# A change to a kernel

A Trainium2 kernel in raw Bass. Each change is traced through the code before it is run; then its result is given, and at the end why.

## The inputs

From the reference program:

~~~python
D_MODEL = 2048
BATCH = 1
SEQ = 256
DEPTH = 1
D_RNN = 2048
RNN_HEADS = 16
RNN_BLOCK = D_RNN // RNN_HEADS
CONV_WIDTH = 4
LRU_C = 8.0
MLA_HEADS = 16
Q_LORA = 512
KV_LORA = 512
QK_NOPE = 128
QK_ROPE = 64
V_HEAD = 128
ROPE_THETA = 10000.0
Q_BLOCK = 128
PEER_HEADS = 8
N_KEYS = 128
N_EXPERTS = N_KEYS * N_KEYS
D_KEY = 256
PEER_TOPK = 16
PEER_CHUNK = 128
DN_ALPHA = (2.0 * DEPTH) ** 0.25
DN_BETA = (8.0 * DEPTH) ** -0.25
LN_EPS = 1e-5
RMS_EPS = 1e-6
IN_WIDTHS = (D_RNN, D_RNN, Q_LORA, KV_LORA, QK_ROPE, D_MODEL, D_MODEL)
IN_COLS = sum(IN_WIDTHS)
IN_SPLITS = tuple(int(v) for v in np.cumsum(IN_WIDTHS)[:-1])
kernel_name = "hybrid_rglru_mla_peer_deepnorm_adaln"
~~~

The reference program's inputs, by name, type and shape:

~~~text
x: float32 [1, 256, 2048]
c: float32 [1, 2048]
positions: int32 [1, 256]
w_ada: float32 [1, 2048, 12288]
b_ada: float32 [1, 12288]
w_in: float32 [1, 2048, 9280]
conv_w: float32 [1, 4, 2048]
conv_b: float32 [1, 2048]
w_rg_a: float32 [1, 16, 128, 128]
b_rg_a: float32 [1, 2048]
w_rg_x: float32 [1, 16, 128, 128]
b_rg_x: float32 [1, 2048]
rg_lambda: float32 [1, 2048]
w_rnn_out: float32 [1, 2048, 2048]
q_norm_g: float32 [1, 512]
w_uq: float32 [1, 512, 3072]
kv_norm_g: float32 [1, 512]
w_ukv: float32 [1, 512, 4096]
w_mla_out: float32 [1, 2048, 2048]
w_o: float32 [1, 2048, 2048]
ln1_g: float32 [1, 2048]
ln1_b: float32 [1, 2048]
peer_wq: float32 [1, 2048, 2048]
peer_keys: float32 [1, 2, 128, 128]
peer_u: float32 [1, 16384, 2048]
peer_v: float32 [1, 16384, 2048]
ln2_g: float32 [1, 2048]
ln2_b: float32 [1, 2048]
~~~

## The kernel

This version passes the check below. Parts that the changes do not touch are left out, as marked.

~~~python
import math
from contextlib import ExitStack
import numpy as np
import concourse.bass as bass
from concourse import mybir
F32 = mybir.dt.float32
F32R = mybir.dt.float32r
U32 = mybir.dt.uint32
I32 = mybir.dt.int32
ALU = mybir.AluOpType
ACT = mybir.ActivationFunctionType
AX_X = mybir.AxisListType.X
P = 128
D = 2048
S = 256
NT = S // P
KT = D // P
# ... lines 18 to 22 left out
PH, NK, TOPK = 8, 128, 16
# ... lines 24 to 27 left out
GELU_C, GELU_S = 0.044715, 2.0 * math.sqrt(2.0 / math.pi)
# ... lines 29 to 33 left out
UNIT = 2048
RING = 4
B_QC, B_KVC, B_XR, B_G, B_G2, B_RNN, B_MLA, B_O, B_WQ, B_END = 0, 1, 2, 10, 12, 18, 22, 26, 30, 34
# ... lines 37 to 39 left out
GROUP = 4
FRONT, ARENA = 20480, 32520
K_ID, K_MASK, K_ROT, K_IOTA, K_INVF, K_ONES, K_END = 0, 128, 512, 640, 656, 657, 785
# ... lines 43 to 66 left out
def layouts(a):
    w_in, w_ada = a["w_in"][0], a["w_ada"][0]
    first = w_ada[:, :2 * D].reshape(2, RING, 2, P, 2, 4, 512).transpose(5, 0, 1, 3, 2, 4, 6)
# ... lines 70 to 74 left out
    out = {
# ... lines 76 to 81 left out
        "w_uqr": uq[:, :, :, NOPE:].transpose(1, 0, 2, 3).reshape(P, LT * HEADS * ROPE),
        "w_uq_h": uq[:, :, :, :NOPE].transpose(2, 1, 0, 3).reshape(HEADS * P, LT * NOPE),
        "w_uk_h": ukv[:, :, :, :NOPE].transpose(2, 1, 0, 3).reshape(HEADS * P, LT * NOPE),
        "w_uv_p": ukv[:, :, :, NOPE:].reshape(LT, P, HEADS // 2, 2 * VH).transpose(2, 1, 0, 3).reshape(HEADS // 2 * P, LT * 2 * VH),
        "w_rg": gates.transpose(1, 0, 3, 2, 4).reshape(4 * 2 * P, 4 * P),
        "keysT": a["peer_keys"][0].transpose(2, 0, 1).reshape(P, 2 * NK),
# ... lines 88 to 95 stand in the diff
    def __init__(self, eng, sem):
        self.eng, self.sem, self.base, self.n = eng, sem, 0, 0
    def do(self, ins):
        ins.then_inc(self.sem, 1)
        self.n += 1
        return ins
    def wait(self):
        self.eng.wait_ge(self.sem, self.base + self.n)
    def enter(self, i, first, per):
        self.kept, self.per = self.base + self.n, per
        self.base, self.n = i * per + (self.kept - first * per), 0
    def leave(self, rounds):
        assert self.n == self.per, (self.n, self.per)
        self.base, self.n = self.kept + rounds * self.per, 0
def build(nc, t, out):
    with ExitStack() as ctx:
        def sem(name):
            return ctx.enter_context(nc.semaphore(name))
        with nc.sbuf_tensor("front", [P, FRONT], F32) as front, nc.sbuf_tensor("arena", [P, ARENA], F32) as arena:
# ... lines 115 to 118 left out
        ps = ctx.enter_context(nc.psum_tensor("ps", [P, 8, 512], F32))
        R_RING, R_MODS, R_PADA = 0, 8192, 16384
        R_HT, R_WORK, R_HG, R_G, R_OT, R_SM = 0, 4096, 14336, 18432, 26624, 30720
        def at(off, n):
            return arena[:, off:off + n]
        def infront(off, n):
            return front[:, off:off + n]
# ... lines 126 to 128 left out
        def small(n):
            sm[0] += n
            assert sm[0] <= ARENA
            return sm[0] - n
        ring = [infront(R_RING + UNIT * s, UNIT) for s in range(RING)]
        ring3 = [r.rearrange("p (t c) -> p t c", t=4) for r in ring]
        mods = [infront(R_MODS + D * i, D) for i in range(4)]
        pada = [infront(R_PADA + D * i, D) for i in range(2)]
# ... lines 137 to 142 left out
        ident = cst[:, K_ID:K_ID + P]
# ... lines 144 to 160 left out
        o_bn = [small(24) for _ in range(NT)]
        bn6 = [at3(o, 4, 6) for o in o_bn]
        mv2, rstd2 = (at3(small(2 * NT), NT, 2) for _ in range(2))
        shift2 = at(small(NT), NT)
        mv, rstd, shift = ([v[:, T, :] for T in range(NT)] for v in (mv2, rstd2, shift2.unsqueeze(2)))
        zraw = at(small(8), 8)
# ... lines 167 to 173 stand in the diff
        qcT, kvT = at3(W, LT, S), at3(W + 1024, LT, S)
        cosT, sinT, krT = (at(W + o, S) for o in (2048, 2304, 2560))
        qkn = [at(W + 2816 + 2 * S * i, 2 * S) for i in range(2)]
        uqr = at3(R_G, LT, HEADS * ROPE)
        o_qr, o_qrs = R_G + 4096, R_G + 6144
        vv = [at3(R_OT + S * h, NT, VH) for h in range(HEADS)]
# ... lines 180 to 207 left out
        h2 = [at(W + 2 * D + D * i, D) for i in range(NT)]
# ... lines 209 to 215 left out
        tops, topi, topf = tk_at(2 * TOPK), tk_at(2 * TOPK).bitcast(U32), tk_at(2 * TOPK)
# ... lines 217 to 226 left out
            return fresh[:, 3072:4096], (split["hg"][:, 3072:4096] if i < 26 else fresh[:, 0:1024])
        def by_tile(part):
            return part.rearrange("p (k s) -> p k s", k=KT)
# ... lines 230 to 236 stand in the diff
        ln1 = [at(R_HG, D), at(R_HG + D, D)]
        ln2 = [at(R_G + 2 * D, D), at(R_OT, D)]
        ln_t = at(R_OT + D, D)
        norm_rows = arena[0:4, R_G + 2 * D:R_G + 3 * D]
        zeros = colA
# ... lines 242 to 248 stand in the diff
        in_ring = [sem(f"in_ring{i}") for i in range(RING)]
        in_head = [sem(f"in_head{i}") for i in range(2)]
# ... lines 251 to 258 left out
        in_ada = [sem(f"in_ada{i}") for i in range(3)]
        in_ada2 = [sem(f"in_ada2_{i}") for i in range(4)]
# ... lines 261 to 269 stand in the diff
        acc_ok, modc_done, hT_ok = (sem(n) for n in ("acc_ok", "modc_done", "hT_ok"))
        unit_used, out_act, out_dve = (sem(n) for n in ("unit_used", "out_act", "out_dve"))
# ... lines 272 to 278 left out
        mod_done, mod_ok, mix_ok, mix_t, mix_hi = (sem(n) for n in ("mod_done", "mod_ok", "mix_ok", "mix_t", "mix_hi"))
        var_ok, std1_ok, h2T_done, h2T_out = (sem(n) for n in ("var_ok", "std1_ok", "h2T_done", "h2T_out"))
        sc_done, sc_out, stage_ok, best_ok, gexp_ok, topk_ok, zero_ok = (sem(n) for n in (
            "sc_done", "sc_out", "stage_ok", "best_ok", "gexp_ok", "topk_ok", "zero_ok"))
        shift_ok, norm_ok, norm1_ok = sem("shift_ok"), sem("norm_ok"), sem("norm1_ok")
        decay_ok = sem("decay_ok")
# ... lines 285 to 290 stand in the diff
            return ps[:, 2 * (b % 2):2 * (b % 2) + 2, :]
        @block.sync
        def _(sp):
            sp.dma_start(at(o_par, P + 24 + 6 * KT), t["par"]).then_inc(in_par, 16)
            def ada(j, i, first):
                for s in range(RING):
                    if not first:
                        sp.wait_ge(ada_used, i * 8 + (16 * j + 2 * (s - 3)))
                    sp.dma_start(ring[s], t["ada_first"][bass.ds(i * (RING * P) + (8 * j + s) * P, P), :]).then_inc(in_ring[s], 16)
# ... lines 300 to 303 left out
            for j in range(4):
                if j == 0:
                    ada(0, 0, True)
                    sp.dma_start(at(R_HT, KT * S), t["xT"]).then_inc(in_xT, 16)
                with sp.Fori(1 if j == 0 else 0, 2) as i:
                    ada(j, i, False)
                for c, b in enumerate((B_QC, B_KVC, B_XR)):
                    if j >= 2:
                        sp.wait_ge(unit_used, 3 * j - 5 + c)
# ... lines 313 to 318 left out
            def units(w, g, b):
                for s in range(RING):
                    sp.wait_ge(unit_used, b * RING + (s - 3))
                    sp.dma_start(ring[s], t[w][bass.ds(g * (RING * P) + s * P, P), :]).then_inc(in_ring[s], 16)
            sp.dma_start(at(R_G, LT * HEADS * ROPE), t["w_uqr"]).then_inc(in_uqr, 16)
            sp.wait_ge(ada_used, 2 * ADA_UNITS)
            for s in range(RING):
                sp.dma_start(ring[s][:, 0:1024], half_unit(1, s)).then_inc(in_ring[s], 16)
# ... lines 327 to 335 left out
            def unit_load(b, s):
                sp.wait_ge(unit_used, 4 * b + s - 3)
                sp.dma_start(ring[s], input_unit(b, s)).then_inc(in_ring[s], 16)
# ... lines 339 to 368 left out
            sp.dma_start(at3(W, NT, D), t["x"][0].rearrange("(t p) c -> p t c", p=P)).then_inc(in_x2, 16)
# ... lines 370 to 372 left out
            sp.wait_ge(unit_used, 4 * (B_RNN + 4))
            for i, n in enumerate(("ln1_g", "ln1_b")):
                sp.dma_start(ln1[i], bass.AP(t[n].tensor, t[n].offset, [[0, P], [1, D]])).then_inc(in_ln1, 16)
            with sp.Fori(0, 4) as g:
                units("w_o_u", g, g + B_O)
            def query_weights(u, landed):
                sp.dma_start(wslot[u], t["peer_wq_u"][u * P:(u + 1) * P, :]).then_inc(landed, 16)
            sp.wait_ge(slo_ok, 16)
            query_weights(9, in_wq[9])
            for s in range(RING):
                sp.wait_ge(unit_used, 4 * B_WQ + s - 3)
# ... lines 384 to 390 left out
            sp.wait_ge(unit_used, 4 * B_WQ + 5)
            query_weights(15, in_wq[15])
            for s in range(RING):
                sp.wait_ge(unit_used, 4 * B_WQ + s + 6)
# ... lines 395 to 402 left out
            sp.wait_ge(in_out, 64 * NT)
        @block.gpsimd
        def _(pool):
# ... lines 406 to 420 left out
            for e in range(TOPK):
                s = first_u[e]
                if e == 0:
                    pool.wait_ge(topk_ok, 1)
                elif s == 2 and e < 4:
                    pool.wait_ge(dots_done, 2 * GROUP)
                elif s in first_u[:e]:
# ... lines 428 to 504 stand in the diff
                return pe.matmul(o, l, r, start=start, stop=stop, skip_group_check=True, **k)
            pe.wait_ge(in_cst, 16)
            def unit(b, s):
                o = psblock(b).rearrange("p b (h c) -> p (b h) c", h=2)
                pe.wait_ge(in_ring[s], 16 * (b + SLOT_BASE))
                w = ring[s][:, 0:1024].rearrange("p (t c) -> p t c", t=4)
# ... lines 511 to 514 left out
                last.then_inc(unit_used, 1)
# ... lines 516 to 529 left out
            def early_unit(j, c):
# ... lines 531 to 537 left out
                last.then_inc(unit_used, 1)
# ... lines 539 to 553 left out
            mm(ps[:, 4, 0:S], cst[:, K_ROT:K_ROT + P], krraw, True, True).then_inc(krot_done, 1)
# ... lines 555 to 641 left out
            def head_unit(b, s):
# ... lines 643 to 649 left out
                for k in range(4):
# ... lines 651 to 656 left out
                    for T in range(NT if b >= B_G else 0):
                        rows, ot = slice(T * P, (T + 1) * P), psblock(b)[:, T, :]
# ... lines 659 to 689 left out
            def split_blocks(b0, src, evac, ready, first=0, rounds=2, between=None, behind=None):
                hi, lo = by_tile(src[0]), by_tile(src[1])
                with pe.Fori(first, rounds) as g:
                    for k2 in range(2):
# ... lines 694 to 697 left out
                        for s in range(RING):
# ... lines 699 to 702 left out
                            for k in range(4):
                                kt = 4 * s + k
                                start, end = kt == 0, kt == KT - 1
                                for T in range(NT):
                                    rows = slice(T * P, (T + 1) * P)
# ... lines 708 to 713 left out
            def modulation(ch):
                pe.wait_ge(col_ok, 6 if ch == 3 else 5)
                if ch:
                    pe.wait_ge(mod_ok, ch)
                for kt in range(KT):
                    last = mm(ps[:, 4 + kt // 4, kt % 4 * P:(kt % 4 + 1) * P],
                              arena[:, o_mod + (2 + ch) * KT + kt:o_mod + (2 + ch) * KT + kt + 1].to_broadcast([P, P]), ident, True, True)
                last.then_inc(mod_done, 1)
# ... lines 722 to 725 left out
            def branch_blocks(first, rounds, between=None):
                split_blocks(B_G2, S_HT, lambda g, k: pe.wait_ge(out_act, g * 2 + (B_G2 + k - 1)),
                             first=first, rounds=rounds, between=between, ready=lambda s: pe.wait_ge(slo_ok, s + 1))
            def attended_blocks(first, rounds, behind):
                split_blocks(B_MLA, S_OT, lambda g, k: pe.wait_ge(out_dve, g * 2 + (5 + k)),
                             first=first, rounds=rounds, ready=lambda s: pe.wait_ge(slo_ok, 12), behind=behind)
            def output_blocks(first, rounds, behind=None):
                split_blocks(B_O, S_MIX, lambda g, k: pe.wait_ge(out_dve, g * 2 + (9 + k)),
                             first=first, rounds=rounds, ready=lambda s: pe.wait_ge(slo_ok, 12 + s + 1), behind=behind)
# ... lines 735 to 780 left out
            def query_unit(u, half=(0, 1, 2, 3), depth=(0, 1, 2, 3)):
# ... lines 782 to 787 left out
                else:
                    pe.wait_ge(in_ring[s], 16 * (B_WQ + SLOT_BASE))
# ... lines 790 to 802 left out
            def first_half(m, s):
                if m == 0:
                    pe.wait_ge(in_ring[s], 16 * (B_WQ + SLOT_BASE))
# ... lines 806 to 810 left out
            def first_scores(m):
                pe.wait_ge(*((half_ok, 1) if m == 0 else (out_act, B_RNN + 1)))
                mm(ps[:, 2 + m, 0:P], qT[0][:, m, 0:P], keysT[:, m, :], True, True).then_inc(score0_done, 1)
# ... lines 814 to 842 left out
            query_unit(0, (2, 3)).then_inc(unit_used, 1)
            for s in range(1, RING):
                query_unit(s, (2, 3)).then_inc(unit_used, 1)
            for b in range(1, 4):
                pe.wait_ge(*((stage_ok, 2) if b == 1 else (out_act, B_RNN + b)))
                for s in range(RING):
                    query_unit(RING * b + s).then_inc(unit_used, 1)
                    if s == 0:
# ... lines 851 to 872 stand in the diff
                for j in range(4):
                    last = mm(ps[:, j, :], ident[0:4, n:n + 1].to_broadcast([4, P]), norm_rows[:, j * 512:(j + 1) * 512], True, True)
                last.then_inc(rows_ok, 1)
            pe.wait_ge(zero_ok, 1)
            for T in range(NT):
                pe.wait_ge(*((out_act, B_RNN + 5) if T == 0 else (mod_ok, 4)))
# ... lines 879 to 885 stand in the diff
                    for n in range(4):
                        products(PH + n, T)
                        row_broadcast(n)
                with pe.Fori(1 if T == 0 else PH + 4, (T + 1) * PH - 1) as H:
                    products(H, T)
                if T == 0:
                    products(PH - 1, T, end=True)
# ... lines 893 to 900 stand in the diff
            A = act.activation
            act.dma_start(cst, t["cst"]).then_inc(in_cst, 16)
            pos = t["positions"]
            act.dma_start(pt[0].bitcast(I32), bass.AP(pos.tensor, pos.offset, [[0, P], [1, S]])).then_inc(in_pos, 16)
            act.wait_ge(in_par, 16)
            A(sigc, colB[:, 0:16], ACT.Sigmoid).then_inc(sigc_ok, 1)
            act.wait_ge(y_need, 1)
            A(lt[1], lt[0], ACT.Exp, scale=-1.0).then_inc(y_ok, 1)
            act.wait_ge(r_ok, 1)
            A(pt[3], pt[2], ACT.Sin).then_inc(sin_ok, 1)
            A(pt[4], pt[2], ACT.Sin, scale=0.5).then_inc(sin_ok, 1)
            def latent(b, off, bank):
                act.wait_ge(unit_used, 10 + b)
                A(at(off, 1024), ps[:, bank:bank + 2, :].rearrange("p b c -> p (b c)"), ACT.Copy).then_inc(out_act, 1)
# ... lines 915 to 917 left out
            A(krraw, ps[:, 4, 0:S], ACT.Copy).then_inc(kr_out, 1)
            def channels_out(b, off, func=ACT.Copy):
                act.wait_ge(unit_used, 4 * (b + 1))
# ... lines 921 to 924 left out
            for i in range(2):
                act.wait_ge(ssq_done, i + 1)
                A(rs2[i], ps[:, 6 + i, 0:S], ACT.Sqrt, bias=eps_rms, scale=1.0 / RANK).then_inc(std_ok, 1)
            act.wait_ge(hT_ok, KT)
            A(S_HT[0], at(S_HT[2], KT * S), ACT.Copy).then_inc(shi_ok, 1)
            for g in range(4):
                act.wait_ge(q_done, g + 1)
                A(at(o_qr + 512 * g, 512), ps[:, 4 + g, :], ACT.Copy).then_inc(q_out, 1)
            def head_weight(i):
# ... lines 934 to 937 left out
                else:
                    act.wait_ge(unit_used, 4 * b + s - 1 if i > 1 else 4 * B_XR + 5)
# ... lines 940 to 945 left out
                A(wh[1], ring[s][:, 1024:2048], ACT.Copy).then_inc(whi_ok, 1)
            head_weight(0)
            head_weight(1)
            act.wait_ge(unit_used, 4 * (B_XR + 2))
            A(infront(GR + 512, 512), ps[:, 3, :], ACT.Copy).then_inc(out_act, 1)
            def output(h):
                act.wait_ge(h_o, h + 1)
                A(at(R_OT + S * h, S), ps[:, 7, S:2 * S], ACT.Copy).then_inc(h_oout, 1)
            def probabilities(h):
# ... lines 955 to 957 left out
                A(at(W + 4736, 3 * P), ps[:, 6, 0:3 * P], ACT.Copy).then_inc(h_tout, 1)
            def gate_out(g, k):
# ... lines 960 to 963 left out
                act.sem_inc(gates_out, 1)
            def recurrence(g):
# ... lines 966 to 975 left out
                A(at(GT, 1024), at(GT, 1024), ACT.Sigmoid, scale=GELU_S).then_inc(gelu_ok, 1)
                act.wait_ge(tanh_ok, g + 1)
                A(infront(TP, 1024), infront(TP, 1024), ACT.Sqrt).then_inc(sqrt_ok, 1)
                if g == 3:
                    act.wait_ge(unit_used, 4 * B_SPLIT + 26)
# ... lines 981 to 983 left out
            for h in range(HEADS):
# ... lines 985 to 991 left out
                A(qkn[h % 2], ps[:, 4, :], ACT.Copy).then_inc(h_qkout, 1)
                act.wait_ge(h_v, h + 1)
                A(at3(R_OT + S * (h - h % 2), 2, S)[:, :, h % 2 * VH:(h % 2 + 1) * VH], ps[:, 7, 0:2 * VH].rearrange("p (a c) -> p a c", a=2), ACT.Copy).then_inc(h_vout, 1)
# ... lines 995 to 1005 left out
                A(sc[:, P:3 * P], sc[:, P:3 * P], ACT.Exp, bias=snm[:, 1:2], scale=SM_SCALE, accum_out=ssum[:, 1:2]).then_inc(h_exp, 1)
# ... lines 1007 to 1015 left out
            def high(src):
                A(src[0], at(src[2], KT * S), ACT.Copy).then_inc(shi_ok, 1)
            def weight(g, b, s):
                act.wait_ge(in_ring[s], g * 32 + 16 * (b + SLOT_BASE))
                act.wait_ge(unit_used, g * 8 + (4 * b + s - 1))
                A(whi[s % 2], ring[s], ACT.Copy).then_inc(whi_ok, 1)
# ... lines 1022 to 1036 left out
            def branch_gate(g, b):
                k = b % 2
                act.wait_ge(unit_used, g * 8 + 4 * (b + 1))
                if b == B_G2:
                    act.wait_ge(mod_used, 4 * KT)
                A(arena[:, bass.ds(g * 2048 + (R_G + 2048 + 1024 * k), 1024)],
                  ps[:, 2 * k:2 * k + 2, :].rearrange("p b c -> p (b c)"), ACT.Sigmoid).then_inc(out_act, 1)
            act.wait_ge(wlo_ok, 4 * (B_G2 - B_SPLIT) + 2)
# ... lines 1045 to 1051 stand in the diff
            modulation(1)
            def mixed_high(j):
                act.wait_ge(mix_t, j + 1)
                A(split["w1"][:, 1024 * j:1024 * (j + 1)], ps[:, 4 + 2 * (j % 2):6 + 2 * (j % 2), :].rearrange("p b c -> p (b c)"), ACT.Copy).then_inc(mix_hi, 1)
# ... lines 1056 to 1074 left out
            def norm(T, c, n):
                act.wait_ge(shift_ok, n)
                x = x1[T][:, 512 * c:512 * (c + 1)]
                A(x, x, ACT.Identity, bias=shift[T], scale=rstd[T][:, 1:2]).then_inc(norm_ok, 1)
# ... lines 1079 to 1090 left out
            def stage_scores(H, ahead):
                A(stage, arena[:, bass.ds(H * (2 * NK) + (R_OT + ahead * 2 * NK), 2 * NK)], ACT.Copy).then_inc(stage_ok, 1)
            def gate_exp(H, ahead):
                act.wait_ge(best_ok, H + (ahead + 1))
                A(gexp, best, ACT.Exp, bias=negbest, accum_out=gsum).then_inc(gexp_ok, 1)
            def query(b):
                k = b % 2
                act.wait_ge(unit_used, 4 * (B_WQ + b + 1))
                if b >= 2:
                    act.wait_ge(sc_done, b - 1)
                A(at(R_G + KT * S + 1024 * k, 1024), ps[:, 2 * k:2 * k + 2, :].rearrange("p b c -> p (b c)"), ACT.Copy).then_inc(out_act, 1)
            def scores_out(b):
# ... lines 1103 to 1110 stand in the diff
                for i in range(GROUP):
                    last = A(arena[:, bass.ds(H * TOPK + (o_gate + n * GROUP + i), 1)], zs[:, c0 + i:c0 + i + 1], ACT.Copy, scale=zg[:, c0 + i:c0 + i + 1])
                last.then_inc(a_ok, 1)
            def diagonals(H, q):
                act.wait_ge(a_ok, H * (TOPK // GROUP) + (q + 3))
# ... lines 1116 to 1122 stand in the diff
                return A(qT[0][:, m, 0:P], ps[:, m, 0:P], ACT.Copy)
            def first_stage(m):
                act.wait_ge(score0_done, m + 1)
                A(stage[:, m * NK:(m + 1) * NK], ps[:, 2 + m, 0:NK], ACT.Copy).then_inc(stage_ok, 1)
# ... lines 1127 to 1137 left out
            A(qT[0][:, 0:2, P:2 * P], ps[:, 0, :].rearrange("p (m s) -> p m s", m=2)[:, :, P:2 * P], ACT.Copy).then_inc(half_ok, 1)
            gate_exp(0, 0)
            act.sem_inc(a_ok, 2)
            act.wait_ge(unit_used, 4 * (B_WQ + 1))
            A(at(R_G + KT * S + 512, 512), ps[:, 1, :], ACT.Copy).then_inc(out_act, 1)
            scores_out(0)
# ... lines 1144 to 1182 stand in the diff
                A(rstd[T][:, 0:1], mv[T][:, 1:2], ACT.Sqrt, bias=eps_ln).then_inc(std1_ok, 1)
            last = NT * PH - 1
# ... lines 1185 to 1218 stand in the diff
            me = Chain(dve, dve_s)
            V = dve
            TT, TS, STT = V.tensor_tensor, V.tensor_scalar, V.scalar_tensor_tensor
            me.do(V.memset(eps_rms, RMS_EPS))
            me.do(V.memset(eps_ln, LN_EPS))
# ... lines 1224 to 1229 left out
            def softplus():
# ... lines 1231 to 1234 left out
                dve.sem_inc(y_need, 1)
# ... lines 1236 to 1256 left out
            def angles():
# ... lines 1258 to 1267 left out
                c1 = 6.28125
# ... lines 1269 to 1277 left out
                dve.sem_inc(r_ok, 1)
# ... lines 1279 to 1515 left out
            def last_rows(g, i):
                dve.wait_ge(in_ada2[i % 4], g * 32 + (3 * 64 + 16 * (i // 4 + 1)))
                dve.wait_ge(mod_used, g * 8 + (7 * KT + i))
                STT(last_part, ada_raw2[i % 4], cact[:, bass.ds(g * 8 + i, 1)], last_part, ALU.mult, ALU.add).then_inc(mod_used, 1)
# ... lines 1520 to 1569 left out
            def joined_affine(g, i):
                if i == 1:
                    mixed_low(3)
                if i == 2:
                    dve.wait_ge(in_ln1, 32)
                    dve.wait_ge(mod_ok, 3)
# ... lines 1576 to 1599 left out
            def last_stats(T):
# ... lines 1601 to 1605 left out
                V.bn_aggr(mv[T], bn6[T][:, :, :]).then_inc(var_ok, 1)
            def last_scale(T):
# ... lines 1608 to 1610 left out
                TS(shift[T], mv[T][:, 0:1], rstd[T][:, 1:2], -1.0, ALU.mult, ALU.mult).then_inc(shift_ok, 1)
            dve.wait_ge(unit_used, 4 * B_WQ)
# ... lines 1613 to 1615 left out
            dve.sem_inc(out_dve, 1)
# ... lines 1617 to 1621 left out
            for c in range(2):
                dve.wait_ge(h2T_done, c + 1)
                for a in range(4):
                    kt = 4 * c + a
                    last = TS(hT[:, kt, 0:P], ps[:, 4 + c, a * P:(a + 1) * P], g_col[:, kt:kt + 1], b_col[:, kt:kt + 1], ALU.mult, ALU.add)
                last.then_inc(h2T_out, 1)
            for c in range(4):
                xs = x1[1][:, 512 * c:512 * (c + 1)]
# ... lines 1630 to 1636 stand in the diff
            pairs = [(cand.rearrange("p a b -> p (a b)"), best, bestj)]
            def hold():
                me.wait()
                dve.sem_inc(dve_gate, 1)
# ... lines 1641 to 1655 left out
            def top_halves(H):
                if isinstance(H, int) and H == 0:
                    for a in range(2):
                        dve.wait_ge(stage_ok, a + 1)
                        dve.sem_inc(dve_gate, 1)
                        top16(halves[a:a + 1])
                else:
# ... lines 1663 to 1673 stand in the diff
            def experts(H):
                me.wait()
                me.do(TS(ranki[:, 0:TOPK], bestj, 4, None, ALU.logical_shift_right))
                me.do(TS(ranki[:, TOPK:], bestj, 15, None, ALU.bitwise_and))
                me.wait()
                me.do(V.tensor_copy(rankf, ranki))
# ... lines 1680 to 1688 left out
                STT(arena[:, bass.ds(H * TOPK + o_idx, TOPK)].bitcast(U32), keyf[:, 0:TOPK], float(NK), keyf[:, TOPK:], ALU.mult, ALU.add
                    ).then_inc(topk_ok, 1)
# ... lines 1691 to 1703 left out
            dve.wait_ge(h2T1_out, 6)
            V.memset(zeros, 0.0).then_inc(zero_ok, 1)
# ... lines 1706 to 1716 stand in the diff
                TT(u, u, z, ALU.mult).then_inc(z_ok, 1)
            for e in range(TOPK):
                s, q = first_u[e], e // GROUP
                if e % GROUP == 0:
                    dve.wait_ge(a_ok, q + 1)
                dve.wait_ge(in_u[s], 16 * (first_u[:e + 1].count(s)))
                V.tensor_tensor_reduce(uslot[s], uslot[s], h2[0], 1.0, 0.0, ALU.mult, ALU.add, zraw[:, e % 8:e % 8 + 1]).then_inc(dots_done, 1)
                if e % GROUP == GROUP - 1:
# ... lines 1725 to 1741 stand in the diff
                    cs = slice(512 * c, 512 * (c + 1))
                    me.do(STT(x1[T][:, cs], x1[T][:, cs], mv[T][:, 0:1], ln2[0][:, cs], ALU.subtract, ALU.mult))
                    if c == 0:
                        dve.wait_ge(std1_ok, T + 3)
                        me.do(V.reciprocal(rstd[T][:, 1:2], rstd[T][:, 0:1]))
                    me.wait()
                    STT(x1[T][:, cs], x1[T][:, cs], rstd[T][:, 1:2], ln2[1][:, cs], ALU.mult, ALU.add).then_inc(ln2_ok, 1)
            def residual_of(T, cs):
                me.wait()
                me.do(STT(x1[T][:, cs], x1[T][:, cs], ALPHA, h2[T][:, cs], ALU.mult, ALU.add))
                me.wait()
                me.do(V.bn_stats(bn6[T][:, cs.start // 512, :], x1[T][:, cs]))
            def chunk(c):
# ... lines 1755 to 1761 stand in the diff
                    gated_sum(0, c)
                me.wait()
                dve.sem_inc(rows_need, 1)
            def norm_row(n, op):
                dve.wait_ge(rows_ok, n + 1)
                for T in range(NT):
                    me.do(TT(x1[T], x1[T], ps[:, 0:4, :].rearrange("p b c -> p (b c)"), op))
                me.wait()
                dve.sem_inc(rows_need, 1)
            def first_stats():
                for c in range(4):
                    residual_of(0, chunk(c))
                me.wait()
                V.bn_aggr(mv[0], bn6[0][:, :, :]).then_inc(var_ok, 1)
            def first_rows():
                dve.wait_ge(ln2_rows_ok, 2)
                normalized(0)
# ... lines 1779 to 1798 stand in the diff
            me.wait()
            V.bn_aggr(mv[1], bn6[1][:, :, :]).then_inc(var_ok, 1)
            normalized(1)
INPUTS = ("x", "c", "positions", "w_ada", "b_ada", "w_in", "conv_w", "conv_b", "w_rg_a", "b_rg_a", "w_rg_x", "b_rg_x",
          "rg_lambda", "w_rnn_out", "q_norm_g", "w_uq", "kv_norm_g", "w_ukv", "w_mla_out", "w_o", "ln1_g", "ln1_b",
# ... lines 1804 to 1815 left out
~~~

## The check

Each version is built for the chip and then run in the instruction-level simulator with its race detector on. The run must end, and the outputs must be finite and agree with the reference within bounds. A version can fail by a data race, a semaphore race, a deadlock, NaN or inf, wrong values, a read of memory that it has not written, or a refusal by the build. The simulator fills memory that was never written with NaN and refuses most reads of bytes that still belong to an earlier tile. The race detector takes semaphore waits and drains, with what follows from them, as order. Queue order serves between TensorE's matmuls and transposes, except in the row-tile case below; on another engine it does not order a compute instruction's write after an earlier compute instruction's read, whatever the distance. It also counts as data races, when nothing orders them, two engines on one PSUM bank and 32-partition quadrant, reads included; two matmuls from different row tiles of one tiling mode into one bank and quadrant; and two Pool instructions in which different Q7 cores both read or both write the same 16 partitions, the cores being counted from each operand's start partition. A wait on an engine's compute instruction covers its earlier compute instructions. Most reads of SBUF or PSUM bytes last written under another tensor's name are refused, padding included.

## Change 1, to the kernel above

~~~diff
--- before.py
+++ after.py
@@ -88,8 +88,9 @@
     }
     for n in ("w_rnn_out", "w_mla_out", "w_o", "peer_wq"):
         out[n + "_u"] = unit_rows(a[n][0], wide)
-    for n in ("ln1_g", "ln1_b", "ln2_g", "ln2_b", "peer_u", "peer_v"):
+    for n in ("ln1_g", "ln1_b", "ln2_g", "ln2_b"):
         out[n] = a[n]
+    out["peer_uv"] = np.concatenate([a["peer_u"][0], a["peer_v"][0]], axis=1).reshape(-1, D)
     return {n: np.ascontiguousarray(v) for n, v in out.items()}
 DOTS_STEPS, TOPK_STEPS = 12, 25
 class Chain:
@@ -167,7 +168,7 @@
         zu = at(small(8), 8)
         zg = at(small(8), 8)
         zs = at(small(8), 8)
-        idxu, idxv = (at(small(8), 8).bitcast(U32) for _ in range(2))
+        idx8 = at(small(8), 8).bitcast(U32)
         o_gate = small(NT * EXPERTS)
         o_idx = small(NT * EXPERTS)
         W = R_WORK
@@ -230,7 +231,7 @@
         whi = [split["pada"][:, UNIT * i:UNIT * (i + 1)] for i in range(2)]
         wlo = [split["ring"][:, UNIT * i:UNIT * (i + 1)] for i in range(RING)]
         reused = [pada[1], mods[0], at(R_G, D), at(R_G + D, D)]
-        wslot = ring + [pada[0]] + reused + [at(R_G + 3 * D, D), mods[3]] + reused + [pada[0]]
+        wslot = ring + [pada[0]] + reused + [at(R_G + 3 * D, D), infront(R_MODS + 3 * D, D)] + reused + [pada[0]]
         wslot3 = [w.rearrange("p (t c) -> p t c", t=4) for w in wslot]
         ln_cols = colA[:, 0:2 * KT]
         g_col, b_col = colA[:, 32:32 + KT], colA[:, 48:48 + KT]
@@ -242,7 +243,10 @@
         zeros4 = zeros.unsqueeze(1).to_broadcast([P, 4, P])
         qT = [at3(R_G + KT * S + 1024 * i, 4, S) for i in range(2)]
         uslot = [at(R_HG, D), at(R_HG + D, D), mods[1], mods[2]] + ring
-        vslot = [at(R_G + 3 * D, D)] + reused + [pada[0], at(R_HT, D), at(R_HT + D, D)]
+        gate2 = at(R_G + 3 * D, D)
+        vslot = [infront(R_MODS + 3 * D, D)] + reused + [pada[0], at(R_HT, D), at(R_HT + D, D)]
+        pair = [at(R_HG, 2 * D), infront(R_RING, 2 * D), infront(R_RING + 2 * D, 2 * D), infront(R_MODS + 2 * D, 2 * D),
+                infront(R_MODS, 2 * D), at(R_G, 2 * D), infront(R_PADA, 2 * D), at(R_HT, 2 * D)]
         first_u = (0, 1, 2, 3, 4, 5, 6, 7, 0, 1, 2, 3, 4, 5, 6, 7)
         diag = [at(W + 8192 + P * i, P) for i in range(8)]
         in_cst, in_par, in_pos, in_xT, in_kr = (sem(n) for n in ("in_cst", "in_par", "in_pos", "in_xT", "in_kr"))
@@ -261,9 +265,10 @@
         mod_used, col_ok = sem("mod_used"), sem("col_ok")
         in_u = [sem(f"in_u{i}") for i in range(8)]
         in_v = [sem(f"in_v{i}") for i in range(8)]
+        in_pair = in_u
         dve_s, act_s, pool_s = sem("dve_self"), sem("act_self"), sem("pool_self")
         rope_ok = sem("rope_ok")
-        pool_gate, dve_gate = sem("pool_gate"), sem("dve_gate")
+        pool_gate, dve_gate, act_gate = sem("pool_gate"), sem("dve_gate"), sem("act_gate")
         ada_used = sem("ada_used")
         sigc_ok, y_need, y_ok = (sem(n) for n in ("sigc_ok", "y_need", "y_ok"))
         r_ok, sin_ok = sem("angles_ok"), sem("sin_ok")
@@ -285,6 +290,10 @@
         whi_ok, wlo_ok, shi_ok, slo_ok = (sem(n) for n in ("whi_ok", "wlo_ok", "shi_ok", "slo_ok"))
         dots_done, z_ok, a_ok, diag_ok, pv_done, y_done = (sem(n) for n in ("dots_done", "z_ok", "a_ok", "diag_ok", "pv_done", "y_done"))
         ln2_ok, in_out = sem("ln2_ok"), sem("in_out")
+        rows = t["peer_uv"]
+        row_pairs = rows.rearrange("(n two) d -> n (two d)", two=2)
+        def pair_landed(H, e):
+            return H * 32 + (16 * (e // 8) + 16)
         ada_v = t["w_ada"][0].rearrange("(t p) c -> p t c", p=P)
         block = ctx.enter_context(nc.Block())
         def psblock(b):
@@ -428,77 +437,53 @@
                     pool.wait_ge(dots_done, 2 * GROUP + first_u.index(s) + 1)
                 elif s >= 4:
                     pool.wait_ge(unit_used, 4 * B_WQ + s - 3)
-                pool.indirect_dma_start(uslot[s], None, t["peer_u"][0], bass.IndirectOffsetOnAxis(arena[:, o_idx + e:o_idx + e + 1].bitcast(U32), 0)
+                pool.indirect_dma_start(uslot[s], None, rows, bass.IndirectOffsetOnAxis(arena[:, o_idx + e:o_idx + e + 1].bitcast(U32), 0)
                                         ).then_inc(in_u[s], 16)
-            def index_group(ix, H, e):
+            def index_at(e):
+                return bass.IndirectOffsetOnAxis(arena[:, o_idx + e:o_idx + e + 1].bitcast(U32), 0)
+            def first_v(e):
+                if e < 8:
+                    pool.wait_ge(unit_used, 4 * B_WQ + (11, 12, 13, 14, 15, 16, 16, 16)[e])
+                else:
+                    pool.wait_ge(pv_done, 2 * GROUP + e - 7)
+                pool.indirect_dma_start(vslot[e % 8], None, rows, index_at(e), element_offset=D).then_inc(in_v[e % 8], 16)
+            def first_pair(s):
+                pool.wait_ge(dots_done, 2 * GROUP + (10, 14, 16, 16, 16, 16, 16, 16)[s])
+                if s >= 3:
+                    pool.wait_ge(pv_done, 2 * GROUP + (9, 11, 13, 14, 16)[s - 3])
+                pool.indirect_dma_start(pair[s], None, row_pairs, index_at(TOPK + s)).then_inc(in_pair[s], 16)
+            def pair_group(H, e):
                 pool.sem_inc(pool_gate, 1)
-                me.do(pool.tensor_copy(ix[:, e % 8:e % 8 + GROUP], arena[:, bass.ds(H * TOPK + (o_idx + e), GROUP)].bitcast(U32)))
+                me.do(pool.tensor_copy(idx8[:, e % 8:e % 8 + GROUP], arena[:, bass.ds(H * TOPK + (o_idx + e), GROUP)].bitcast(U32)))
                 me.wait()
                 pool.sem_inc(pool_gate, 1)
-            def u_group(H, ahead, q):
-                e = ahead * TOPK + q * GROUP
-                if q == 0:
-                    pool.wait_ge(topk_ok, H + (ahead + 1))
-                pool.wait_ge(dots_done, H * TOPK + (e + GROUP))
-                index_group(idxu, H, e)
-                for s in range(e % 8, e % 8 + GROUP):
-                    pool.indirect_dma_start(uslot[s], None, t["peer_u"][0], bass.IndirectOffsetOnAxis(idxu[:, s:s + 1], 0)).then_inc(in_u[s], 16)
-            def v_group(H, q):
-                e = q * GROUP
-                pool.wait_ge(pv_done, H * TOPK + (e + GROUP))
-                index_group(idxv, H, e)
-                for s in range(e % 8, e % 8 + GROUP):
-                    pool.indirect_dma_start(vslot[s], None, t["peer_v"][0], bass.IndirectOffsetOnAxis(idxv[:, s:s + 1], 0)).then_inc(in_v[s], 16)
-            def first_v(s):
-                pool.wait_ge(unit_used, 4 * B_WQ + (10, 12, 13, 14, 15, 16, 16, 16)[s])
-                pool.indirect_dma_start(vslot[s], None, t["peer_v"][0], bass.IndirectOffsetOnAxis(arena[:, o_idx + s:o_idx + s + 1].bitcast(U32), 0)
-                                        ).then_inc(in_v[s], 16)
-            u_group(0, 1, 0)
-            first_v(0)
-            u_group(0, 1, 1)
-            u_group(0, 1, 2)
-            for s in (1, 2, 3):
-                first_v(s)
-            u_group(0, 1, 3)
-            for s in (4, 5, 6, 7):
-                first_v(s)
-            for q in (2, 3):
-                v_group(0, q)
+                for i in range(e, e + GROUP):
+                    s = i % 8
+                    pool.wait_ge(pv_done, H * TOPK + (i + 1))
+                    pool.sem_inc(pool_gate, 1)
+                    pool.indirect_dma_start(pair[s], None, row_pairs, bass.IndirectOffsetOnAxis(idx8[:, s:s + 1], 0)).then_inc(in_pair[s], 16)
+            pool.wait_ge(topk_ok, 2)
+            first_pair(0)
+            for e in (0, 1):
+                first_v(e)
+            first_pair(1)
+            for e in (2, 3):
+                first_v(e)
+            first_pair(2)
+            for e in range(4, TOPK):
+                first_v(e)
+            for s in range(3, 8):
+                first_pair(s)
             last = NT * PH - 1
-            with pool.Fori(1, last - 2) as H:
-                me.enter(H, 1, 2 * TOPK // GROUP)
-                for q in range(TOPK // GROUP):
-                    u_group(H, 1, q)
-                    v_group(H, q)
-            me.leave(last - 3)
-            u_group(last - 1, 0, 0)
-            v_group(last - 2, 0)
-            v_group(last - 2, 1)
-            u_group(last - 1, 0, 1)
-            v_group(last - 2, 2)
-            u_group(last - 1, 0, 2)
-            v_group(last - 2, 3)
-            v_group(last - 1, 0)
-            u_group(last - 1, 0, 3)
-            v_group(last - 1, 1)
-            u_group(last, 0, 0)
-            v_group(last - 1, 2)
-            v_group(last - 1, 3)
-            u_group(last, 0, 1)
-            v_group(last, 0)
-            u_group(last, 0, 2)
-            v_group(last, 1)
-            pool.wait_ge(dots_done, last * TOPK + 3 * GROUP + GROUP)
-            def one(table, e, slots, landed):
-                o, s = o_idx + last * TOPK + e, e % 8
-                pool.indirect_dma_start(slots[s], None, t[table][0], bass.IndirectOffsetOnAxis(arena[:, o:o + 1].bitcast(U32), 0)).then_inc(landed[s], 16)
-            for u, v in ((12, 8), (13, None), (14, 9), (15, 10), (None, 11)):
-                if u is not None:
-                    one("peer_u", u, uslot, in_u)
-                if v is not None:
-                    pool.wait_ge(pv_done, last * TOPK + v + 1)
-                    one("peer_v", v, vslot, in_v)
-            v_group(last, 3)
+            with pool.Fori(1, last) as H:
+                me.enter(H, 1, TOPK // GROUP)
+                for e in range(8, 8 + TOPK, GROUP):
+                    if e == TOPK:
+                        pool.wait_ge(topk_ok, H + 2)
+                    pair_group(H, e)
+                me.leave(last - 1)
+            for e in (8, 12):
+                pair_group(last, e)
         @block.tensor
         def _(pe):
             def mm(o, l, r, start, stop, **k):
@@ -851,22 +836,27 @@
                         scores(b - 1)
             scores(3)
             pe.sem_inc(pv_done, 2 * GROUP)
+            def first_products():
+                for e in range(TOPK):
+                    s = e % 8
+                    pe.wait_ge(in_v[s], 16 * (e // 8 + 1))
+                    pe.wait_ge(diag_ok, e + 1)
+                    for j in range(4):
+                        last = mm(ps[:, j, :], diag[s], vslot[s][:, j * 512:(j + 1) * 512], False, False)
+                    last.then_inc(pv_done, 1)
             def products(H, T, count=TOPK, end=False):
                 for e in range(count):
-                    q = e % (2 * GROUP)
-                    pe.wait_ge(in_v[q], H * 32 + 16 * (e // (2 * GROUP) + 1))
+                    s = e % 8
+                    pe.wait_ge(in_pair[s], pair_landed(H, e))
                     pe.wait_ge(diag_ok, H * TOPK + (e + 1))
                     for j in range(4):
-                        last = mm(ps[:, 4 * T + j, :], diag[q], vslot[q][:, j * 512:(j + 1) * 512], False, end and e == TOPK - 1)
+                        last = mm(ps[:, 4 * T + j, :], diag[s], pair[s][:, D + j * 512:D + (j + 1) * 512], False, end and e == TOPK - 1)
                     last.then_inc(pv_done, 1)
-            def last_products(H, T, count):
+            def last_product(H, T):
                 pe.wait_ge(diag_ok, H * TOPK + TOPK)
-                for e in range(TOPK - count, TOPK):
-                    pe.wait_ge(in_v[e % 8], H * 32 + 32)
+                pe.wait_ge(in_pair[7], pair_landed(H, TOPK - 1))
                 for j in range(4):
-                    for e in range(TOPK - count, TOPK):
-                        last = mm(ps[:, 4 * T + j, :], diag[e % 8], vslot[e % 8][:, j * 512:(j + 1) * 512], False, e == TOPK - 1)
-                    last.then_inc(y_done, 1)
+                    mm(ps[:, 4 * T + j, :], diag[7], pair[7][:, D + j * 512:D + (j + 1) * 512], False, True).then_inc(y_done, 1)
             def row_broadcast(n):
                 pe.wait_ge(in_rows, 64)
                 pe.wait_ge(*((ln2_rows_ok, 1) if n == 3 else (rows_need, n + 1)))
@@ -879,7 +869,7 @@
                 for j in range(4):
                     mm(ps[:, 4 * T + j, :], zeros, zeros4, True, False)
                 if T == 0:
-                    products(0, 0)
+                    first_products()
                     pe.wait_ge(sc_out, 12)
                     modulation(3)
                 else:
@@ -893,8 +883,8 @@
                     pe.wait_ge(pv_done, 2 * GROUP + EXPERTS)
                     pe.sem_inc(y_done, 4)
                 else:
-                    products(NT * PH - 1, T, count=TOPK - 2)
-                    last_products(NT * PH - 1, T, 2)
+                    products(NT * PH - 1, T, count=TOPK - 1)
+                    last_product(NT * PH - 1, T)
         @block.scalar
         def _(act):
             me = Chain(act, act_s)
@@ -1045,7 +1035,7 @@
             weights(B_G2, branch_gate, rounds=3)
             def modulation(ch):
                 act.wait_ge(mod_done, ch + 1)
-                A(mods[ch], ps[:, 4:8, :].rearrange("p b c -> p (b c)"), ACT.Copy).then_inc(mod_ok, 1)
+                A(gate2 if ch == 3 else mods[ch], ps[:, 4:8, :].rearrange("p b c -> p (b c)"), ACT.Copy).then_inc(mod_ok, 1)
             high(S_OT)
             modulation(0)
             weights(B_RNN)
@@ -1103,8 +1093,8 @@
                 act.wait_ge(sc_done, b + 1)
                 for T in range(NT):
                     A(at(R_OT + D * T + 512 * b, 512), ps[:, 4 + 2 * (b % 2) + T, :], ACT.Copy).then_inc(sc_out, 1)
-            def weigh(H, ahead, q):
-                n, c0, c1 = ahead * (TOPK // GROUP) + q, q % 2 * GROUP, (q % 2 + 1) * GROUP
+            def weigh(H, q):
+                n, c0, c1 = q, q % 2 * GROUP, (q % 2 + 1) * GROUP
                 act.wait_ge(z_ok, H * (TOPK // GROUP) + (n + 1))
                 me.do(A(zs[:, c0:c1], zu[:, c0:c1], ACT.Sigmoid, scale=GELU_S))
                 me.wait()
@@ -1116,7 +1106,20 @@
                 for i in range(GROUP):
                     e = q * GROUP + i
                     act.wait_ge(pv_done, H * TOPK + (e + 1))
+                    act.sem_inc(act_gate, 1)
                     A(diag[e % 8], ident, ACT.Copy, scale=arena[:, bass.ds(H * TOPK + (o_gate + e), 1)]).then_inc(diag_ok, 1)
+            def last_rows(n, e0, e1):
+                H, o = NT * PH - 1, o_gate + (NT * PH - 1) * TOPK
+                act.wait_ge(z_ok, H * (TOPK // GROUP) + 4 + n)
+                me.do(A(zs[:, e0 % 8:e1 % 8 + 1], zu[:, e0 % 8:e1 % 8 + 1], ACT.Sigmoid, scale=GELU_S))
+                me.wait()
+                for e in range(e0, e1 + 1):
+                    last = A(at(o + e, 1), zs[:, e % 8:e % 8 + 1], ACT.Copy, scale=zg[:, e % 8:e % 8 + 1])
+                last.then_inc(a_ok, 1)
+                act.wait_ge(a_ok, H * (TOPK // GROUP) + 6 + n)
+                for e in range(e0, e1 + 1):
+                    act.wait_ge(pv_done, H * TOPK + (e + 1))
+                    A(diag[e % 8], ident, ACT.Copy, scale=at(o + e, 1)).then_inc(diag_ok, 1)
             act.sem_inc(sc_out, 4)
             def half_out(m):
                 act.wait_ge(half_done, m + 1)
@@ -1144,39 +1147,37 @@
             act.wait_ge(sc_out, 6)
             act.wait_ge(topk_ok, 1)
             stage_scores(0, 1)
-            weigh(0, 0, 0)
-            weigh(0, 0, 1)
+            weigh(0, 0)
+            weigh(0, 1)
             gate_exp(0, 1)
             query(1)
             scores_out(1)
             act.wait_ge(sc_out, 8)
             act.wait_ge(topk_ok, 2)
             stage_scores(0, 2)
-            weigh(0, 0, 2)
-            weigh(0, 0, 3)
+            weigh(0, 2)
+            weigh(0, 3)
             query(2)
             scores_out(2)
-            weigh(0, 1, 0)
-            gate_exp(0, 2)
             query(3)
             scores_out(3)
             act.wait_ge(sc_out, 12)
-            diagonals(0, 0)
-            for q in range(1, TOPK // GROUP):
-                weigh(0, 1, q)
+            for q in range(TOPK // GROUP):
                 diagonals(0, q)
-            modulation(3)
+            def head(H, staged=True, first=0):
+                for q in range(first, TOPK // GROUP):
+                    weigh(H, q)
+                    diagonals(H, q)
+                    if q == 0:
+                        gate_exp(H, 1)
+                    if q == 1 and staged:
+                        act.wait_ge(topk_ok, H + 2)
+                        act.sem_inc(act_gate, 1)
+                        stage_scores(H, 2)
             def loop(first, end):
                 with act.Fori(first, end) as H:
                     me.enter(H, first, TOPK // GROUP)
-                    for q in range(TOPK // GROUP):
-                        if q == 0:
-                            act.wait_ge(topk_ok, H + 2)
-                            stage_scores(H, 2)
-                        if q == 1:
-                            gate_exp(H, 2)
-                        weigh(H, 1, q)
-                        diagonals(H, q)
+                    head(H)
                 me.leave(end - first)
             def ln2_std(T):
                 act.wait_ge(var_ok, T + 3)
@@ -1185,34 +1186,27 @@
             def ln2_row(n, dst):
                 act.wait_ge(rows_ok, n + 1)
                 A(dst, ps[:, 0:4, :].rearrange("p b c -> p (b c)"), ACT.Copy).then_inc(ln2_rows_ok, 1)
-            loop(1, PH + 4)
+            weigh(1, 0)
+            diagonals(1, 0)
+            modulation(3)
+            gate_exp(1, 1)
+            weigh(1, 1)
+            diagonals(1, 1)
+            act.wait_ge(topk_ok, 3)
+            stage_scores(1, 2)
+            head(1, first=2)
+            loop(2, PH + 4)
             ln2_row(2, ln2[1])
-            loop(PH + 4, last - 2)
+            loop(PH + 4, last - 1)
             ln2_row(3, ln2[0])
             ln2_std(0)
-            act.wait_ge(topk_ok, last)
-            stage_scores(last, 0)
-            diagonals(last - 2, 0)
-            diagonals(last - 2, 1)
-            weigh(last - 1, 0, 0)
-            gate_exp(last, 0)
-            weigh(last - 1, 0, 1)
-            diagonals(last - 2, 2)
-            weigh(last - 1, 0, 2)
-            diagonals(last - 2, 3)
-            diagonals(last - 1, 0)
-            weigh(last - 1, 0, 3)
-            diagonals(last - 1, 1)
-            weigh(last, 0, 0)
-            diagonals(last - 1, 2)
-            diagonals(last - 1, 3)
-            weigh(last, 0, 1)
-            diagonals(last, 0)
-            diagonals(last, 1)
-            weigh(last, 0, 2)
-            diagonals(last, 2)
-            weigh(last, 0, 3)
-            diagonals(last, 3)
+            head(last - 1, staged=False)
+            for q in range(3):
+                weigh(last, q)
+                diagonals(last, q)
+            last_rows(0, 12, 13)
+            last_rows(1, 14, 14)
+            last_rows(2, 15, 15)
             ln2_std(1)
         @block.vector
         def _(dve):
@@ -1630,7 +1624,7 @@
                 TS(xs, xs, rstd[1][:, 1:2], shift[1], ALU.mult, ALU.add).then_inc(norm1_ok, 1)
             def topk(H):
                 top_halves(H)
-                top_pairs()
+                top_pairs(H)
                 experts(H)
                 expert_gates(H)
             halves = [(stage[:, a * NK:(a + 1) * NK], tops[:, a * TOPK:(a + 1) * TOPK], topi[:, a * TOPK:(a + 1) * TOPK]) for a in range(2)]
@@ -1663,11 +1657,14 @@
                     dve.wait_ge(stage_ok, H + 2)
                     dve.sem_inc(dve_gate, 1)
                     top16(halves)
-            def top_pairs():
+            def top_pairs(H):
                 me.do(TT(cand, tops[:, 0:TOPK].unsqueeze(2).to_broadcast([P, TOPK, TOPK]),
                          tops[:, TOPK:].unsqueeze(1).to_broadcast([P, TOPK, TOPK]), ALU.add))
                 me.wait()
-                me.do(V.tensor_copy(topf, topi))
+                if isinstance(H, int) and H == 0:
+                    me.do(TS(topf, topi, 2.0, None, ALU.mult))
+                else:
+                    me.do(V.tensor_copy(topf, topi))
                 hold()
                 top16(pairs)
                 TS(negbest, best[:, 0:1], -1.0, None, ALU.mult).then_inc(best_ok, 1)
@@ -1706,11 +1703,13 @@
             me.wait()
             dve.sem_inc(dots_done, 2 * GROUP)
             def gelu_of(H, q):
-                c0, c1 = q % 2 * GROUP, (q % 2 + 1) * GROUP
-                dve.wait_ge(dots_done, H * TOPK + (q * GROUP + 3 * GROUP))
+                gelu_rows(H, q * GROUP, q * GROUP + GROUP)
+            def gelu_rows(H, e0, e1):
+                c0, c1 = e0 % 8, e0 % 8 + e1 - e0
+                dve.wait_ge(dots_done, H * TOPK + (2 * GROUP + e1))
                 z, u = zraw[:, c0:c1], zu[:, c0:c1]
                 me.do(TT(u, z, z, ALU.mult))
-                me.do(TT(zg[:, c0:c1], z, arena[:, bass.ds(H * TOPK + (o_gate + q * GROUP), GROUP)], ALU.mult))
+                me.do(TT(zg[:, c0:c1], z, arena[:, bass.ds(H * TOPK + (o_gate + e0), e1 - e0)], ALU.mult))
                 me.wait()
                 me.do(TS(u, u, GELU_C, 1.0, ALU.mult, ALU.add))
                 me.wait()
@@ -1725,17 +1724,30 @@
                     gelu_of(0, q)
                 if e == 2 * GROUP - 1:
                     topk(1)
-            def dots(H, T, topk_too):
+            def dot(H, T, e):
+                s = e % 8
+                dve.wait_ge(in_pair[s], pair_landed(H, e))
+                u = pair[s][:, 0:D]
+                V.tensor_tensor_reduce(u, u, h2[T], 1.0, 0.0, ALU.mult, ALU.add, zraw[:, s:s + 1]).then_inc(dots_done, 1)
+            def dots(H, T):
                 for q in range(TOPK // GROUP):
-                    b = q % 2
-                    c0, c1 = b * GROUP, (b + 1) * GROUP
                     dve.wait_ge(a_ok, H * (TOPK // GROUP) + (q + 1))
-                    for s in range(c0, c1):
-                        dve.wait_ge(in_u[s], H * 32 + 16 * (q // 2 + 1))
-                        V.tensor_tensor_reduce(uslot[s], uslot[s], h2[T], 1.0, 0.0, ALU.mult, ALU.add, zraw[:, s:s + 1]).then_inc(dots_done, 1)
+                    for e in range(q * GROUP, (q + 1) * GROUP):
+                        dot(H, T, e)
                     gelu_of(H, q)
-                    if q == 0 and topk_too:
+                    if q == 0:
                         topk(H + 1)
+            def last_dots(H, T):
+                for q in range(3):
+                    dve.wait_ge(a_ok, H * (TOPK // GROUP) + (q + 1))
+                    for e in range(q * GROUP, (q + 1) * GROUP):
+                        dot(H, T, e)
+                    gelu_of(H, q)
+                dve.wait_ge(a_ok, H * (TOPK // GROUP) + 4)
+                for e0, e1 in ((12, 14), (14, 15), (15, 16)):
+                    for e in range(e0, e1):
+                        dot(H, T, e)
+                    gelu_rows(H, e0, e1)
             def normalized(T):
                 dve.wait_ge(var_ok, T + 3)
                 for c in range(4):
@@ -1755,7 +1767,7 @@
                 return slice(512 * c, 512 * (c + 1))
             def gated_sum(T, c):
                 dve.wait_ge(y_done, 4 * T + c + 1)
-                me.do(TT(h2[T][:, chunk(c)], ps[:, 4 * T + c, :], mods[3][:, chunk(c)], ALU.mult))
+                me.do(TT(h2[T][:, chunk(c)], ps[:, 4 * T + c, :], gate2[:, chunk(c)], ALU.mult))
             def sums_read():
                 dve.wait_ge(mod_ok, 4)
                 for c in range(4):
@@ -1779,20 +1791,19 @@
             def loop(first, end, T):
                 with dve.Fori(first, end) as H:
                     me.enter(H, first, DOTS_STEPS + TOPK_STEPS)
-                    dots(H, T, True)
+                    dots(H, T)
                 me.leave(end - first)
             loop(1, PH, 0)
-            dots(PH, 1, True)
-            dots(PH + 1, 1, True)
+            dots(PH, 1)
             sums_read()
-            dots(PH + 2, 1, True)
+            dots(PH + 1, 1)
             norm_row(0, ALU.mult)
-            dots(PH + 3, 1, True)
+            dots(PH + 2, 1)
             norm_row(1, ALU.add)
             first_stats()
-            loop(PH + 4, NT * PH - 1, 1)
+            loop(PH + 3, NT * PH - 1, 1)
             first_rows()
-            dots(NT * PH - 1, 1, False)
+            last_dots(NT * PH - 1, 1)
             for c in range(4):
                 gated_sum(1, c)
                 residual_of(1, chunk(c))
~~~

### Trace

1. The hunks in order.
- `layouts`: `peer_uv` replaces `peer_u` and `peer_v`; row 2n is u of expert n, row 2n+1 is v.
- `idx8` replaces `idxu`, `idxv`.
- `wslot[10]` is respelled, same bytes as `mods[3]`.
- `gate2` takes arena `R_G + 3 * D`; `vslot[0]` moves to `mods[3]`; eight `pair` buffers of `2 * D`.
- `in_pair = in_u`; new `act_gate`.
- `rows`, `row_pairs`, `pair_landed`.
- Pool: `first_v`, `first_pair`, `pair_group`, a new `Fori(1, last)` with `me.enter` and `me.leave`.
- PE: `first_products`, `products` from `pair`, `last_product`; banks 0 to 7.
- ACT: `modulation(3)` into `gate2`; `weigh` loses `ahead`; `last_rows`; `head`; new order.
- DVE: `top_pairs(H)` doubles `topi` for H = 0; `gelu_rows`, `dot`, `last_dots`; `gated_sum` reads `gate2`; new tail order.

2. Indices. For head 0, `topf` is doubled, and `experts` forms `keyf[:, 0:TOPK] * NK + keyf[:, TOPK:]`. If `keyf` is selected from `topf` (lines left out), the result is 2n, the u row of `rows`; `element_offset=D` reaches row 2n+1. Heads 1 onward keep n and index `row_pairs`. The largest value, 32766, is exact in fp32. A `uint32` input to `TS` is converted like any stream element. The indices are consistent.

3. `in_pair` counts. Head 0 loads each `in_u[s]` twice, leaving 32. `first_pair(s)` brings 48, and `pair_landed(1, 0)` = 32 + 16 = 48. Trip H = 1 loads e = 8..15 (64 = `pair_landed(1, 8)`) and e = 16..23, head 2's first half (80 = `pair_landed(2, 0)`). The last load, `pair_group(15, 12)`, gives 15·32 + 32 = 512. All match.

4. Reuse of a pair. `pool.wait_ge(pv_done, H * TOPK + (i + 1))`: with the head start of 8, product g brings `pv_done` to g + 9, so the value 16H + i + 1 means product 16H + i − 8, the previous user of slot i % 8. That product waited on `diag_ok`, after `a_ok`, `z_ok` and `dots_done`, so the dot that rewrites the u half is covered as well.

5. First pairs over old buffers. `pair[0]` covers `uslot[0..1]`, last used by dots 8 and 9: `dots_done` 18 = 8 + 10. `pair[1]` covers `uslot[4..5]`, dots 12 and 13: 22 = 8 + 14. `pair[3]` covers `mods[2]` and `vslot[0]`, product 8: `pv_done` 17 = 8 + 9. `pair[4]` covers `mods[0]` = `vslot[2]`, product 10: 19. `pair[5]` covers `vslot[3..4]`, product 12: 21. `pair[6]` covers `vslot[5]` and `vslot[1]`, product 13: 22. `pair[7]`, product 15: 24. Each constant closes its slot. `pair[7]` also covers `hT`, whose PE readers precede these products in queue order.

6. `gate2`. It is `wslot[9]`, read by `query_unit(9)`. ACT writes it after `mod_done` 4, raised by PE `modulation(3)`, queued after all query units. DVE reads it after `dve.wait_ge(mod_ok, 4)` in `sums_read`. `vslot[0]` is now `wslot[10]`, and the wait rises from 10 to 11: `4 * B_WQ + 11` is the end of unit 10. Ordered.

7. ACT order against DVE. ACT runs `weigh(1, 0)`, `diagonals(1, 0)`, `modulation(3)`, `gate_exp(1, 1)`. DVE raises `z_ok` 5 in `gelu_of(1, 0)` before `topk(2)`, which needs `stage_ok` 4 from `stage_scores(0, 2)`, already issued. `gate_exp(H, 1)` needs `best_ok` H + 2 from `topk(H + 1)`; `stage_scores(H, 2)` follows `topk_ok` H + 2. Staging runs to H = 13, head 15; `head(14, staged=False)` still runs `gate_exp` for head 15. `diagonals(H, q)` needs product 16H + e − 8, which depends on earlier diagonals only. No cycle appears.

8. Tail with the LN rows. PE issues `products(8)`, `row_broadcast(0)` needing `rows_need` 1 from `sums_read`, which follows `dots(8)` and needs `y_done` from head 7. `dots(9)` needs `topk_ok` and pairs of head 9: the first half waits for products 8, e 0..7, the second for products 9, e 0..7, issued after `row_broadcast(0)`, which is free by then. `norm_row(0)` after `dots(9)` frees row 1; `norm_row(1)` after `dots(10)` raises `rows_need` 3. ACT `ln2_row(2)` follows head 11 and needs only `products(11)` behind it. No deadlock there.

9. `last_rows`. `z_ok` after `gelu_of(15, 2)` is 63; the three `gelu_rows` give 64, 65, 66 = 60 + 4 + n. `a_ok` after `weigh(15, 2)` is 2 + 63 = 65; then 66, 67, 68 = 60 + 6 + n. `diag_ok` ends at 256 = `15 * TOPK + TOPK`. The columns 4:6, 6:7, 7:8 are disjoint. The highest `pv_done` wait is 256, and PE reaches 8 + 255. All met.

10. The pool `Chain`. In the diff `me.leave(last - 1)` stands at the indentation of the `for e` line, inside `with pool.Fori(1, last) as H:`. Does the place matter? `leave` emits no instruction; it asserts `self.n == self.per` and sets `base` and `n` in Python. The body is traced once: four `pair_group` calls, one `me.do` each, n = 4 = `TOPK // GROUP`, and the assert holds. It runs after the whole body is traced, so no wait inside the body sees the new base. Inside or outside gives the same program.

11. The round count. `Fori(1, 15)` makes 14 trips and `last - 1` = 14. With K increments before, trip H has base 4H + K − 4: K at H = 1, K + 52 at H = 14, ending at K + 56 = `kept + 14 * 4`. The two tail groups wait for K + 57 and K + 58. The counts agree. The ACT chains agree too: `loop(2, 12)` and `loop(12, 14)` with four `me.do` per `head`. `top_pairs` keeps one `me.do` in either branch, so `TOPK_STEPS` stands.

12. `idx8` reuse. The old groups waited on `dots_done` or `pv_done` before `index_group` overwrote the index columns; `pair_group` copies first and waits afterwards. Is the copy ordered after the gathers that read those columns? Columns 0..3 are written by group (H, 8), read by its four gathers, and rewritten by group (H, 16). Between them group (H, 12) waits on `pv_done` up to 16H + 16, product 16H + 7. The gathers of group (H, 8) feed products 16H + 8..11, so their completion on `in_pair` is not implied by any wait Pool has passed. H = 1: the copy for e = 16 follows `pv_done` 32 and `topk_ok` 3.

13. Does `topk_ok` close it? `topk(2)` runs after dots e 0..3 of head 1, which waited only for `first_pair` loads. It says nothing of e = 8..11. In the old `u_group`, `dots_done` ≥ 16H + e + 4 meant dots through e − 5, covering the gathers of e − 8..e − 5 exactly; `v_group` did the same with `pv_done`. That wait is gone. The `pool_gate` increments have no printed waiter. The Trainium skill, "DMA: Bandwidth & Descriptors", gives the completion semaphore as the ordering a kernel has for a DMA; it does not say when the index operand is read relative to a later Pool instruction. The check grants no queue order on Pool for a write after an earlier read. The copy and the gather's read of `idx8[:, 0:1]` are unordered.

14. Forecast. The misplaced-looking `leave` is harmless, and the counts and buffer hand-overs close. The write into `idx8[:, 0:4]` in trip H = 1 at e = 16 lacks an order after the gathers of e = 8..11 on every schedule. The doubt is whether the detector counts the index read as done at issue. A data race is expected.

Verdict before the run: it fails with a data race (chance of passing: 30 in 100).

### Result

The version failed with a data race.

~~~text
RaceCondition: Single-core race (core 0)
WRITE(arena) without proper synchronization with prior op READ(arena) that updates in_u0 to 64, but this WRITE only waited on in_u0 >= 48.
Prior Instruction I-1148 :  PL DMACopy out=[dt.float32@arena_set+14336:[[32520, 128], [1, 4096]]] in=[dt.float32@in_peer_uv_set:[[4096, 16384], [1, 4096]], dt.uint32@arena_set+31909:[[32520, 128], [1, 1]], R[Pool_last_index_1146]] queue=qPoolDynamic mode=Copy oob_is_err=True cce_op=AluOpType.bypass single_packet=False ant_dge_precooked=False  update:S[in_u0]+=16
Current Instruction I-1214 :  PL TensorCopy out=[dt.uint32@arena_set+31909:[[32520, 128], [1, 4]]] in=[dt.uint32@arena_set:R[Pool_tmp_1219][[32520, 128], [1, 4]]]  update:S[pool_self]++1
~~~

## Trying a fix

Steps 12 and 13 found this: `TensorCopy` rewrites `idx8[:, 0:4]` at 31909, whose gather brings `in_u0` to 64, while Pool has waited only for 48. Each index column needs its previous gather's landing before the copy; waiting on `in_pair` directly keeps each buffer's later `pv_done` wait.

~~~diff
--- before.py
+++ after.py
@@ -454,4 +454,6 @@
                 pool.indirect_dma_start(pair[s], None, row_pairs, index_at(TOPK + s)).then_inc(in_pair[s], 16)
             def pair_group(H, e):
+                for i in range(e, e + GROUP):
+                    pool.wait_ge(in_pair[i % 8], pair_landed(H, i - 8))
                 pool.sem_inc(pool_gate, 1)
                 me.do(pool.tensor_copy(idx8[:, e % 8:e % 8 + GROUP], arena[:, bass.ds(H * TOPK + (o_idx + e), GROUP)].bitcast(U32)))
~~~

For H = 1 and e = 16 the wait becomes 64 on each of the four semaphores, exactly the gathers that read those columns; for e = 8 it is 48, from `first_pair`. Every awaited load is already issued, so no cycle arises, and later increments follow the wait. The remaining risks are the extra register-valued waits in the loop and a second race in the reordered buffers that this one hid; the recounted hand-overs make both unlikely. Chance of passing: 82 in 100.

The patched version passed the check.

The pass confirms that waiting on `in_pair` before each index copy removes the race, with no deadlock; the patched version was not run on a chip. It cures the fault through the gathers' completion semaphores, and each buffer keeps its own `pv_done` wait. It gives up an index copy made while earlier gathers of its columns are in flight. In trip H = 1 the waits at e = 8 and e = 12 guard nothing, since `first_pair` does not read `idx8`.

## Why change 1 failed

The rule comes from the check and the message: off TensorE, queue order does not order a compute instruction's write after an earlier compute instruction's read, nor here after a gather's index read, which the detector holds open until the DMA's semaphore arrives. Before the change, `u_group` and `v_group` waited on `dots_done` or `pv_done` before `index_group`.

Whether a chip is harmed is unclear: the Trainium skill, "GPSIMD Engine Reference", says consecutive Pool instructions are no barrier between Q7 cores.

The trace in hindsight. Steps 12 and 13 decided it, with the right copy (H = 1, e = 16) and the right gathers. The message settles step 14's doubt: the index read counts until completion.

Step 8 is false at "the first half waits for products 8, e 0..7": head 9's first half waits for `pv_done` 145..152, products 8, e 8..15. Its "needs only `products(11)` behind it" leaves out `rows_ok` 3, which `row_broadcast(2)` raises after `products(10)` and `rows_need` 3, ahead of `products(11)`. Step 7's "depends on earlier diagonals only" leaves out `in_pair`, on which each product after head 0 also waits.

Step 2 rested on left-out lines for `keyf`; the patched version keeps that code and passes, so the values agree. No second fault showed.

To carry over. When a wait moves from before a Pool index copy to after it, compute which gathers last read those index columns and check that some wait passed before the copy implies their completion semaphore.
